# Splitting the second-norm transposes of the sample group by query part, with one list of tail points that all engines follow

A Trainium2 kernel in raw Bass, reviewed for correctness before it was run.

## The reference

~~~python
import math
import jax, jax.numpy as jnp
from jax import lax
import numpy as np
D_MODEL = 1024
BATCH = 1
SEQ = 128
DEPTH = 2
DEC_BATCH = 1
DEC_SEQ = 512
PAST_LEN = 128
GRID_W = 64
N_HEADS = 8
QK_NOPE = 64
QK_ROPE = 32
V_DIM = 64
Q_RANK = 384
KV_RANK = 256
ROPE_BASE = 10000.0
Q_BLOCK = 128
HY_WIDTH = 512
HY_ORDER = 2
HY_BANDS = 16
HY_EMB = 1 + 2 * HY_BANDS
HY_HIDDEN = 64
SHORT_K = 3
P_HEADS = 8
N_KEYS = 128
N_EXPERTS = N_KEYS * N_KEYS
KEY_DIM = 256
KEY_HALF = KEY_DIM // 2
P_TOPK = 16
TOK_BLOCK = 128
IN_COLS = Q_RANK + KV_RANK + QK_ROPE + (HY_ORDER + 1) * HY_WIDTH + 2 * D_MODEL
EPS = 1e-6
kernel_name = 'hybrid_mla_hyena_peer_diffusion_step'
def _rmsnorm(x, g):
    xf = x.astype(jnp.float32)
    y = xf * lax.rsqrt(jnp.mean(xf * xf, axis=-1, keepdims=True) + EPS)
    return (y * g.astype(jnp.float32)).astype(x.dtype)
def _adaln(cvec, w, b):
    m = jax.nn.silu(cvec) @ w + b
    return jnp.split(m[..., None, :], 6, axis=-1)
def _axial_rope(n_tok):
    rows = n_tok // GRID_W
    row = jnp.repeat(jnp.arange(rows, dtype=jnp.float32), GRID_W)
    col = jnp.tile(jnp.arange(GRID_W, dtype=jnp.float32), rows)
    n_freq = QK_ROPE // 4
    inv = 1.0 / (ROPE_BASE ** (jnp.arange(n_freq, dtype=jnp.float32) / n_freq))
    ang = jnp.concatenate([row[:, None] * inv, col[:, None] * inv], axis=-1)
    return jnp.cos(ang), jnp.sin(ang)
def _apply_rope(x, cos, sin):
    half = QK_ROPE // 2
    x1 = x[..., :half].astype(jnp.float32)
    x2 = x[..., half:].astype(jnp.float32)
    return jnp.concatenate([x1 * cos - x2 * sin, x2 * cos + x1 * sin], axis=-1).astype(x.dtype)
def _mla_attend(qn, qr, kn, kr, v):
    B, Lq = qn.shape[0], qn.shape[1]
    nb = Lq // Q_BLOCK
    scale = 1.0 / math.sqrt(QK_NOPE + QK_ROPE)
    qn_b = qn.reshape(B, nb, Q_BLOCK, N_HEADS, QK_NOPE).swapaxes(0, 1)
    qr_b = qr.reshape(B, nb, Q_BLOCK, N_HEADS, QK_ROPE).swapaxes(0, 1)
    def block(args):
        qn_i, qr_i = args
        s = jnp.einsum('bqhd,bkhd->bhqk', qn_i, kn) + jnp.einsum('bqhr,bkr->bhqk', qr_i, kr)
        p = jax.nn.softmax(s.astype(jnp.float32) * scale, axis=-1).astype(v.dtype)
        return jnp.einsum('bhqk,bkhd->bqhd', p, v)
    o = lax.map(block, (qn_b, qr_b))
    return o.swapaxes(0, 1).reshape(B, Lq, N_HEADS * V_DIM)
def _hyena_filters(n_tok, w1, b1, w2, b2, w3, decay):
    f32 = jnp.float32
    t = jnp.arange(n_tok, dtype=f32) / n_tok
    bands = jnp.arange(1, HY_BANDS + 1, dtype=f32)
    ang = 2.0 * math.pi * t[:, None] * bands
    z = jnp.concatenate([t[:, None], jnp.sin(ang), jnp.cos(ang)], axis=-1)
    f = jnp.sin(z @ w1.astype(f32) + b1.astype(f32))
    f = jnp.sin(f @ w2.astype(f32) + b2.astype(f32))
    h = (f @ w3.astype(f32)).reshape(n_tok, HY_ORDER, 2, HY_WIDTH)
    window = jnp.exp(-decay.astype(f32)[None] * t[:, None, None, None])
    return h * window
def _fft_conv(u, h):
    n = u.shape[1]
    uf = jnp.fft.rfft(u, n=2 * n, axis=1)
    hf = jnp.fft.rfft(h, n=2 * n, axis=0)
    return jnp.fft.irfft(uf * hf[None], n=2 * n, axis=1)[:, :n]
def _bidir_long_conv(u, h_fwd, h_bwd, bias):
    fwd = _fft_conv(u, h_fwd)
    bwd = jnp.flip(_fft_conv(jnp.flip(u, axis=1), h_bwd), axis=1)
    return fwd + bwd + u * bias
def _short_conv(x, w, b):
    n = x.shape[1]
    pad = SHORT_K // 2
    xp = jnp.pad(x, ((0, 0), (pad, pad), (0, 0)))
    y = xp[:, 0:n] * w[0]
    for k in range(1, SHORT_K):
        y = y + xp[:, k:k + n] * w[k]
    return y + b
def _hyena(z, conv_w, conv_b, filt, bias):
    z = _short_conv(z, conv_w, conv_b).astype(jnp.float32)
    parts = jnp.split(z, HY_ORDER + 1, axis=-1)
    y = parts[0]
    for o in range(HY_ORDER):
        y = parts[o + 1] * _bidir_long_conv(y, filt[:, o, 0], filt[:, o, 1], bias[o].astype(jnp.float32))
    return y
def _peer(h, wq, sub_keys, u_tab, v_tab):
    B, L, D = h.shape
    T = B * L
    xt = h.reshape(T, D)
    q = (xt @ wq).reshape(T, P_HEADS, 2, KEY_HALF)
    s = jnp.einsum('thpk,hpnk->thpn', q, sub_keys).astype(jnp.float32)
    s1, i1 = lax.top_k(s[:, :, 0], P_TOPK)
    s2, i2 = lax.top_k(s[:, :, 1], P_TOPK)
    cand = (s1[..., :, None] + s2[..., None, :]).reshape(T, P_HEADS, P_TOPK * P_TOPK)
    cidx = (i1[..., :, None] * N_KEYS + i2[..., None, :]).reshape(T, P_HEADS, P_TOPK * P_TOPK)
    top, pos = lax.top_k(cand, P_TOPK)
    idx = jnp.take_along_axis(cidx, pos, axis=-1)
    g = jax.nn.softmax(top, axis=-1).astype(h.dtype)
    nb = T // TOK_BLOCK
    xb = xt.reshape(nb, TOK_BLOCK, D)
    ib = idx.reshape(nb, TOK_BLOCK, P_HEADS, P_TOPK)
    gb = g.reshape(nb, TOK_BLOCK, P_HEADS, P_TOPK)
    def block(args):
        x_i, i_i, g_i = args
        u = jnp.take(u_tab, i_i, axis=0)
        a = jax.nn.gelu(jnp.einsum('td,thkd->thk', x_i, u))
        return jnp.einsum('thk,thkd->td', a * g_i, jnp.take(v_tab, i_i, axis=0))
    out = lax.map(block, (xb, ib, gb))
    return out.reshape(B, L, D)
def _layer(x, mod, lp, rope, ctx):
    shift1, scale1, gate1, shift2, scale2, gate2 = mod
    B, L, _ = x.shape
    h = _rmsnorm(x, lp['norm_mix']) * (1 + scale1) + shift1
    proj = h @ lp['w_in']
    cuts = [Q_RANK, Q_RANK + KV_RANK, Q_RANK + KV_RANK + QK_ROPE,
            Q_RANK + KV_RANK + QK_ROPE + (HY_ORDER + 1) * HY_WIDTH]
    cq, ckv, kr, hy_in, gates = jnp.split(proj, cuts, axis=-1)
    ckv = _rmsnorm(ckv, lp['kv_norm'])
    q = (_rmsnorm(cq, lp['q_norm']) @ lp['w_uq']).reshape(B, L, N_HEADS, QK_NOPE + QK_ROPE)
    qn, qr = q[..., :QK_NOPE], q[..., QK_NOPE:]
    kr_keys = kr
    if rope is not None:
        cos, sin = rope
        qr = _apply_rope(qr, cos[:, None], sin[:, None])
        kr_keys = _apply_rope(kr, cos, sin)
    ckv_keys = ckv
    if ctx is not None:
        ctx_ckv, ctx_kr = ctx
        ckv_keys = jnp.concatenate([ctx_ckv, ckv], axis=1)
        kr_keys = jnp.concatenate([ctx_kr, kr_keys], axis=1)
    kv = (ckv_keys @ lp['w_ukv']).reshape(B, -1, N_HEADS, QK_NOPE + V_DIM)
    attn = _mla_attend(qn, qr, kv[..., :QK_NOPE], kr_keys, kv[..., QK_NOPE:])
    filt = _hyena_filters(L, lp['hy_w1'], lp['hy_b1'], lp['hy_w2'], lp['hy_b2'], lp['hy_w3'], lp['hy_decay'])
    hy = _hyena(hy_in, lp['hy_conv_w'], lp['hy_conv_b'], filt, lp['hy_bias']).astype(x.dtype)
    g_a, g_b = jnp.split(jax.nn.sigmoid(gates), 2, axis=-1)
    merged = g_a * (attn @ lp['w_oa']) + g_b * (hy @ lp['w_ob'])
    x = x + gate1 * (merged @ lp['w_out'])
    h2 = _rmsnorm(x, lp['norm_ffn']) * (1 + scale2) + shift2
    x = x + gate2 * _peer(h2, lp['peer_wq'], lp['peer_keys'], lp['peer_u'], lp['peer_v'])
    return x, ckv, kr
def setup_inputs(seed: int = 0) -> dict:
    key = jax.random.key(seed)
    ks = iter(jax.random.split(key, 40))
    def nrm(shape, s):
        return jax.random.normal(next(ks), shape, jnp.float32) * s
    D = D_MODEL
    return {
        'x_prompt': nrm((BATCH, SEQ, D), 1.0),
        'x_sample': nrm((DEC_BATCH, DEC_SEQ, D), 1.0),
        'cache_ckv': nrm((DEC_BATCH, DEPTH, PAST_LEN, KV_RANK), 1.0),
        'cache_krope': nrm((DEC_BATCH, DEPTH, PAST_LEN, QK_ROPE), 1.0),
        'c': nrm((DEC_BATCH, D), 1.0),
        'c_ctx': nrm((D,), 1.0),
        'w_ada': nrm((DEPTH, D, 6 * D), 0.5 * D ** -0.5),
        'b_ada': nrm((DEPTH, 6 * D), 0.01),
        'norm_mix': 1.0 + nrm((DEPTH, D), 0.02),
        'norm_ffn': 1.0 + nrm((DEPTH, D), 0.02),
        'w_in': nrm((DEPTH, D, IN_COLS), D ** -0.5),
        'q_norm': 1.0 + nrm((DEPTH, Q_RANK), 0.02),
        'kv_norm': 1.0 + nrm((DEPTH, KV_RANK), 0.02),
        'w_uq': nrm((DEPTH, Q_RANK, N_HEADS * (QK_NOPE + QK_ROPE)), Q_RANK ** -0.5),
        'w_ukv': nrm((DEPTH, KV_RANK, N_HEADS * (QK_NOPE + V_DIM)), KV_RANK ** -0.5),
        'w_oa': nrm((DEPTH, N_HEADS * V_DIM, D), (N_HEADS * V_DIM) ** -0.5),
        'w_ob': nrm((DEPTH, HY_WIDTH, D), HY_WIDTH ** -0.5),
        'w_out': nrm((DEPTH, D, D), D ** -0.5),
        'hy_conv_w': nrm((DEPTH, SHORT_K, (HY_ORDER + 1) * HY_WIDTH), SHORT_K ** -0.5),
        'hy_conv_b': nrm((DEPTH, (HY_ORDER + 1) * HY_WIDTH), 0.01),
        'hy_w1': nrm((DEPTH, HY_EMB, HY_HIDDEN), HY_EMB ** -0.5),
        'hy_b1': nrm((DEPTH, HY_HIDDEN), 0.1),
        'hy_w2': nrm((DEPTH, HY_HIDDEN, HY_HIDDEN), HY_HIDDEN ** -0.5),
        'hy_b2': nrm((DEPTH, HY_HIDDEN), 0.1),
        'hy_w3': nrm((DEPTH, HY_HIDDEN, HY_ORDER * 2 * HY_WIDTH), 0.1 * HY_HIDDEN ** -0.5),
        'hy_decay': jax.random.uniform(next(ks), (DEPTH, HY_ORDER, 2, HY_WIDTH), jnp.float32, 1.0, 10.0),
        'hy_bias': nrm((DEPTH, HY_ORDER, HY_WIDTH), 0.1),
        'peer_wq': nrm((DEPTH, D, P_HEADS * KEY_DIM), D ** -0.5),
        'peer_keys': nrm((DEPTH, P_HEADS, 2, N_KEYS, KEY_HALF), KEY_HALF ** -0.5),
        'peer_u': nrm((DEPTH, N_EXPERTS, D), D ** -0.5),
        'peer_v': nrm((DEPTH, N_EXPERTS, D), P_HEADS ** -0.5),
        'final_norm': 1.0 + nrm((D,), 0.02),
    }
def reference(x_prompt, x_sample, cache_ckv, cache_krope, c, c_ctx, w_ada, b_ada, norm_mix, norm_ffn,
              w_in, q_norm, kv_norm, w_uq, w_ukv, w_oa, w_ob, w_out, hy_conv_w, hy_conv_b,
              hy_w1, hy_b1, hy_w2, hy_b2, hy_w3, hy_decay, hy_bias,
              peer_wq, peer_keys, peer_u, peer_v, final_norm):
    rope = _axial_rope(x_sample.shape[1])
    xp, xs = x_prompt, x_sample
    new_ckv, new_kr = [], []
    for l in range(DEPTH):
        lp = {
            'norm_mix': norm_mix[l], 'norm_ffn': norm_ffn[l], 'w_in': w_in[l],
            'q_norm': q_norm[l], 'kv_norm': kv_norm[l], 'w_uq': w_uq[l], 'w_ukv': w_ukv[l],
            'w_oa': w_oa[l], 'w_ob': w_ob[l], 'w_out': w_out[l],
            'hy_conv_w': hy_conv_w[l], 'hy_conv_b': hy_conv_b[l],
            'hy_w1': hy_w1[l], 'hy_b1': hy_b1[l], 'hy_w2': hy_w2[l], 'hy_b2': hy_b2[l], 'hy_w3': hy_w3[l],
            'hy_decay': hy_decay[l], 'hy_bias': hy_bias[l],
            'peer_wq': peer_wq[l], 'peer_keys': peer_keys[l], 'peer_u': peer_u[l], 'peer_v': peer_v[l],
        }
        mod_ctx = _adaln(c_ctx, w_ada[l], b_ada[l])
        xp, ckv_p, kr_p = _layer(xp, mod_ctx, lp, None, None)
        new_ckv.append(ckv_p)
        new_kr.append(kr_p)
        mod_lat = _adaln(c, w_ada[l], b_ada[l])
        xs, _, _ = _layer(xs, mod_lat, lp, rope, (cache_ckv[:, l], cache_krope[:, l]))
    y_prompt = _rmsnorm(xp, final_norm)
    y_sample = _rmsnorm(xs, final_norm)
    state_ckv = jnp.stack(new_ckv, axis=1)
    state_krope = jnp.stack(new_kr, axis=1)
    return (y_prompt, y_sample, state_ckv, state_krope)
_drawn_inputs = setup_inputs
def setup_inputs(seed=0):
    import zlib
    import numpy as np
    out = dict(_drawn_inputs(seed))
    spreads = {}
    factors = {'cache_ckv': 5.988,
     'cache_krope': 8.0,
     'b_ada': 3.922,
     'norm_mix': 2.967,
     'norm_ffn': 4.453,
     'q_norm': 8.0,
     'kv_norm': 2.831,
     'hy_conv_b': 6.536,
     'final_norm': 2.899}
    for name, (base, spread) in spreads.items():
        noise = np.random.default_rng([zlib.crc32(name.encode()), seed]).standard_normal(out[name].shape)
        drawn = base * np.exp(spread * noise) if base else spread * noise
        out[name] = __import__('jax').numpy.asarray(drawn.astype(out[name].dtype))
    for name, factor in factors.items():
        out[name] = (out[name] * factor).astype(out[name].dtype)
    return out
~~~

## The kernel before

This version passed the check below.

Parts that the change does not touch are left out, as marked.

~~~python
import math
from contextlib import ExitStack
from itertools import chain, islice
import concourse.bass as bass
import numpy as np
from concourse import mybir
D, KD = 1024, 8
DEPTH, SEQ, DEC_SEQ, PAST, GRID_W = 2, 128, 512, 128, 64
NH, NOPE, ROPE, VD, QR, KVR = 8, 64, 32, 64, 384, 256
HQ = NOPE + ROPE
HYW, HID, EMB, BANDS = 512, 64, 33, 16
PH, NK, TOPK = 8, 128, 16
NHP = 2 * PH
N_EXPERTS = NK * NK
IN_COLS = QR + KVR + ROPE + 3 * HYW + 2 * D
HY0, GT0 = QR + KVR + ROPE, QR + KVR + ROPE + 3 * HYW
EPS = 1e-6
TILES = (SEQ + DEC_SEQ) // 128
SLOTS = PH * TOPK
NB = 8
HALF = 2
GROUPS = NB // HALF
TOKEN = 4 // HALF
HALVES = SLOTS // HALF
PAIRS = SLOTS // 2
UNITS = 4
STEPS_S = (TILES - 1) * HALVES
TOKENS_S, TOKENS = STEPS_S // TOKEN, HALVES // TOKEN
WIDTHS = [TOPK // (i + 1) for i in range(TOPK)]
NC = sum(WIDTHS)
RUNS = [(0, 1, 16), (1, 1, 8), (2, 1, 5), (3, 1, 4), (4, 1, 3), (5, 3, 2), (8, 8, 1)]
MAGIC = 12582912.0
TWO_PI_HI = 6.28125
TWO_PI_LO = 2.0 * math.pi - TWO_PI_HI
GELU_A, GELU_C = 0.044715, math.sqrt(2.0 / math.pi)
RING = 6144
LOAD_SEMS = 6
ARENA = 16384
EARLY = 2
def products_at(g, c):
    if not g.latent or c > EARLY:
        return [(c, q) for q in range(4)]
    ahead = [(EARLY, 0), (EARLY, 1)]
    return (ahead if c == 0 else []) + ([(c, 3)] if c < EARLY else [(c, 2), (c, 3)])
def gate_products(g):
    return [p for c in range(KD) for p in products_at(g, c)]
def gates_at(g, c, q):
    return gate_products(g).index((c, q)) + 1
def tanhs_at(g, c, q):
    return [p for p in gate_products(g) if p[1] < 2].index((c, q)) + 1
class Group:
    def __init__(self, name):
        self.name, self.latent = name, name == "s"
        self.t0, self.nt, self.nk, self.gi = (1, 4, 5, 1) if self.latent else (0, 1, 1, 0)
        self.T, self.TK = self.nt * 128, self.nk * 128
        self.ckv_banks = -(-2 * self.nk // 4)
        self.kr_banks = -(-self.nk // 4)
        self.k_pieces = ([(h, 1, 0, 4) for h in range(NH)] if self.latent else []) + \
            [(h, 4, self.nk - 1, 1) for h in (0, 4)]
        self.wb = 2
        self.parts = [(0, 1), (1, 4)] if self.latent else [(0, 1)]
        self.ny = 2 if self.latent else self.nt
        if self.latent:
            self.o = dict(xn=0, cqraw=0, kvraw=1536, cqn=2688, ckvn=4224, qT=0, KT=4096, V=9216, prob=11776, probT=13056,
                          attn=14336, cqnT=9216, ckvT=11776, q_tm=13056, rope=14592,
                          hyT=0, Yf=6144, prodm=12288, ub=10240,
                          merged=0, tg=4096, mtmp=6144, rows=8192, dgr=11264, otmp=4096, xn2=11264, junk2=4608,
                          out3=12288, keys=6144, qh=0, best=2048, scr=4096, inline=4608)
        else:
            self.o = dict(xn=0, cqraw=1024, kvraw=1408, cqn=1696, ckvn=2080, qT=3744, KT=4768, V=5792, prob=6304, probT=6560,
# ... lines 71 to 88 left out
        return q % 8 if self.latent else 2 + q % 6
    def totals(self):
        nt, nk, kp, N = self.nt, self.nk, len(self.k_pieces), self.nt * NH
        nc = 3 + self.ckv_banks + self.kr_banks
        return dict(
            ss1=nt, xn=nt, tr1=8, hT1=8, qkv_ps=2 * nt, qkv_raw=2 * nt, ss_qkv=2 * nt, cn=nt, trc=nc, cT=nc, q_ps=nt, q_tm=nt,
            q_rope=nt if self.latent else 0, trq=2 * nt, qT=2 * nt, k_ps=kp, kT=kp, v_ps=nk, v=nk, s_ps=N, smax=N, prob=N,
            trp=N, pT=N, o_ps=N, attn=nt, tra=nt, aT=nt, hyc_ps=12, hyc_mid=12, hyc=12, tru=2 * nt, u=2 * nt,
            **({} if self.latent else dict(f_ps=2, f_red=2, f=2, h_ps=4, win=4, wh=4, sd=2, K_ps=4, K=4, bias0=2)),
            U_ps=2 * self.ny, ub=4 if self.latent else 0, uo=4 if self.latent else 0, Ym=4 if self.latent else 2, Yc=2 * self.ny,
            y_ps=8, y=8, mg_ps=32 - 3 * EARLY * self.latent, **{n: EARLY * self.latent for n in ("ea_th", "ea", "eb_ps", "eb_th")},
            ea_ps=2 * EARLY * self.latent, th=16 - 2 * EARLY * self.latent, mm=8, mg=8, dgr=4, row_ps=8, row=8, out_ps=4 * nt, r2=4 * nt, xadd=4 * nt,
            ss2=nt, h2=nt, tr2=8, hT2=8, **{n: NHP * len(self.parts) for n in ("qh_ps", "qh", "sc_ps", "sc")}, ctx=32 if self.latent else 0,
            state=0 if self.latent else 32)
    def pace(self):
        nt, k = self.nt, self.T / 512
        at = [20 * k] + [10] * nt + [15] + [8] * nt + [8, 10] + [4.5] * (NH * nt) + [10] + [8 * k + 2] * (6 if self.latent else 12)
        if self.latent:
            at += [4] + [8] * 2 + [3.6] * 4 + [8] * 4 + [3.5] * 4 + [10.5] * EARLY + [4] + [3.6] * 4 + [7.5] * EARLY + [3.5] * 4
        else:
            for o in (0, 1):
                at += [25] + [3.6] * 2 + [4, 7] + [3] * 4
        return at + ([20, 6, 8] + [21 * k + 2] * 5 if self.latent else [21 * k + 2] * 8) + [3.5] * (4 * nt) + [20] + ([4.0] * 17 + [7.0] * 17 if self.latent else [7.5 * k + 1] * 17)
GR = [Group("p"), Group("s")]
DENSE = [(layer, g) for layer in range(DEPTH) for g in GR]
ADA_FIRST = 9
ADA_PIECES = DEPTH * 24
def starts():
    out, at = [], {n: 0 for n in GR[0].totals()}
    for _, g in DENSE:
        out.append(dict(at))
        for n, v in g.totals().items():
            at[n] += v
    return out
START = starts()
def weight_loads():
    out = []
    for d, (layer, g) in enumerate(DENSE):
        nt = g.nt
        if d == 0:
            out += [((d, "ada", i), 2048, None, ("ada_ps", i + 1)) for i in range(ADA_FIRST)]
        at = START[d]
        def free(n, v, at=at):
            return n, at[n] + v
        out += [((d, "qc"), KD * QR, None, free("qkv_ps", 2 * nt)), ((d, "kvc"), KD * (KVR + ROPE), None, free("qkv_ps", 2 * nt)),
                ((d, "uq"), 3 * 768, None, free("q_ps", nt)), ((d, "ukv"), 2048, None, free("v_ps", nk_of(g)))]
        hy = [((d, "hy", i), 2048, None, free("hyc_ps", 2 * i + 2)) for i in range(6)]
# ... lines 136 to 170 left out
LOADS = weight_loads()
PLACED = ring_places(LOADS)
TURN = [n for n, load in enumerate(LOADS) if load[0][1] != "keys"]
TURN_OF = {n: i for i, n in enumerate(TURN)}
# ... lines 175 to 197 left out
SLOT, OCCUPIED = expert_slots()
def of_tile(layer, t, who):
    return [n for n in range((t - 1) * SLOTS, t * SLOTS) if SLOT["s", layer, n][2] == who]
def spread(pace, first, steps, end):
    order, done, at, whole = [], 0, 0.0, sum(pace[first:]) * end
    for k, us in enumerate(pace):
        order.append("D")
        if k >= first:
            at += us
            while done < steps and (done + 0.5) * whole / steps <= at:
                order.append("E")
                done += 1
    return order + ["E"] * (steps - done)
PIECES = 8
INLINE = {4: 0}
FILTER_PASSES = 2 * DEPTH
MODULATION_BESIDE = 53
FILTER_POINTS = 3 * DEPTH + 9 * FILTER_PASSES
PAIR_HEADS = 2
def phases():
    first, done, more = ["P"] * ADA_FIRST, 0, ADA_PIECES + 1 - ADA_FIRST
    for k in range(len(GR[0].pace())):
        first.append("P")
        upto = min(more, -(-more * (k + 1) // MODULATION_BESIDE))
        first += ["C"] * (upto - done)
        done = upto
        if 2 <= k < FILTER_POINTS + 2:
            first.append("F")
    out = [("p", 0, first)]
    for layer in range(DEPTH):
        pace = GR[1].pace()
        wq = len(pace) - 2 * (NHP + 1)
        end = sum(pace[:wq]) / sum(pace)
        order = spread(pace, 0 if layer else 5, UNITS * (PAIRS + 1), end - 0.005)
        if layer == 0:
            for k, n in ((4, 1), (3, 2), (2, 2), (1, 3)):
                order[k:k] = ["R0"] * n
        at = [k for k, name in enumerate(order) if name == "D"]
        assert "E" not in order[at[wq + 4]:]
        order = order[:at[wq + 4] + 1]
        order += ["G"] + ["D"] * 4 + ["V", "R1"] + ["D"] * 4 + ["V", "V", "R1"] + ["D"] * 4 + ["V", "V", "R1", "D"]
        more = layer + 1 < DEPTH
        second, between = NHP, [f"R{j}" for j in (2, 3, 4) for _ in range(PIECES)]
        points, given, first, last = (len(GR[0].pace()) if more else 0), 0, TOKENS + 11, TOKENS_S - 10
        for m in range(5, TOKENS_S + 1):
            order.append("V")
            if second:
                order.append("D")
                second -= 1
            elif between and (more or m < TOKENS or m % 3 == 0):
                order.append(between.pop(0))
                if m == first and between:
                    order.append(between.pop(0))
            if m > first and points:
                assert not between
                upto = min(points, -(-points * (m - first) // (last - first)))
                order += ["P"] * (upto - given)
                given = upto
            if more and TOKENS_S - 10 <= m < TOKENS_S - 2:
                order.append("R0")
        assert not between and not second and given == points
        out.append(("z", layer, order))
    return out
PHASES = phases()
def dense_first(order):
    out, at = [], 0
    for name in order:
# ... lines 265 to 273 left out
GROUP_SEMS = list(GR[0].totals())
SHARED_SEMS = """ada_ps arow mod chain lvec lrow lfil lada0 lada1 lada2 x_in ldec0 ldec1 lw3 lkeys arrived top ge gw gw1 top1 ge1 px
 F_in F_w3 F_decay F_ps F_red F_f F_h F_win F_wh F_bias F_sd F_K F_Ko F_Kd spill0 spill1 rest
 load0 load1 load2 load3 load4 load5 v_pe ttr p_small inner th_p sq th_e gated w_ready diag acc acc_read x_done fsq y_done""".split()
def build(nc, I, O):
    f32, u32, i32 = mybir.dt.float32, mybir.dt.uint32, mybir.dt.int32
    ALU, ACT, AX = mybir.AluOpType, mybir.ActivationFunctionType, mybir.AxisListType
    ctx = ExitStack()
    with ctx:
        def sb(name, words, dt=f32, parts=128):
            return ctx.enter_context(nc.sbuf_tensor("sb_" + name, [parts, words], dt))
# ... lines 285 to 315 left out
        ps = ctx.enter_context(nc.psum_tensor("ps", [128, 8, 512], f32))
        psf = ps[:, :, :].rearrange("p b n -> p (b n)")
        def sem(name):
            return ctx.enter_context(nc.semaphore("k_" + name))
        setup, silu, final = (sem(n) for n in ("setup", "silu", "final"))
        Z = {n: sem(n) for n in SHARED_SEMS}
        gath = [sem(f"gath{b}") for b in range(NB)]
        S = {n: sem("g_" + n) for n in GROUP_SEMS}
# ... lines 324 to 332 left out
        class Views:
            def __init__(self, g):
# ... lines 335 to 362 left out
                B = o["best"]
# ... lines 364 to 378 left out
        h2s = keep[:, :].rearrange("p (j d) -> p j d", d=D)
        def h2_of(g, j):
            return h2s[:, j, :] if g.latent else h2p[:, :]
        def best_of_p(layer):
# ... lines 383 to 402 left out
        class Filters:
            CS = gbufs[:, 0:2048]
# ... lines 405 to 413 left out
        spilled = nc.dram_tensor("spectra", [DEPTH, 4, 128, 2048], f32).ap()
# ... lines 415 to 464 left out
        def _(sp):
# ... lines 466 to 493 left out
            for n, (key, words, fixed, _) in enumerate(LOADS):
# ... lines 495 to 511 left out
                if kind == "uq" and g.latent:
                    sp.wait_ge(Z["arrived"], 4 * (layer + 1))
                    v = views["s"]
                    sp.dma_start(v.ckvn[:, 0, :], I["cache_ckv"][layer]).then_inc(S["ctx"], 16)
                    sp.dma_start(krp[:, 0, NOPE:HQ], I["cache_kr"][layer]).then_inc(S["ctx"], 16)
                if kind == "K" and fixed is not None:
                    sp.wait_ge(*(at("y_ps", 4) if key[2] > 1 else at("aT", g.nt)))
# ... lines 519 to 522 left out
                if kind == "keys":
                    if g.latent:
                        sp.wait_ge(*at("mg", KD))
                    else:
                        sp.wait_ge(*at("h2", g.nt))
                for old in PLACED[key][2]:
                    sp.wait_ge(*freed(old))
# ... lines 530 to 534 left out
                if turn >= LOAD_SEMS:
                    sp.wait_ge(*freed(TURN[turn - LOAD_SEMS]))
                sp.dma_start(weights(key, m, rows), src).then_inc(load_sem[turn % LOAD_SEMS], 16)
                if kind == "uq" and not g.latent:
                    v = views["p"]
# ... lines 540 to 547 left out
                if kind == "dft":
                    sp.wait_ge(*at("Yc", g.ny))
                    filter_loads(d, 1)
            sp.wait_ge(S["qh_ps"], START[-1]["qh_ps"] + 2 * NHP)
            sp.dma_start(hT[:, 0:D], I["final_norm"].partition_broadcast(128)).then_inc(final, 16)
            for t in range(TILES):
                sp.wait_ge(Z["y_done"], t + 1)
# ... lines 555 to 557 left out
        def _(pe):
# ... lines 559 to 599 left out
            def dense(d):
# ... lines 601 to 613 left out
                wq, wkv = weights((d, "qc"), QR), weights((d, "kvc"), KVR + ROPE)
                pe.wait_ge(*at("hT1", KD))
                for j in range(nt):
                    for i, (w, cn) in enumerate(((wq, QR), (wkv, KVR + ROPE))):
# ... lines 618 to 624 left out
                if g.latent:
                    pe.wait_ge(*at("ctx", 32))
                n = 0
                for c in range(3):
# ... lines 629 to 696 left out
                pe.wait_ge(*at("qT", 2 * nt))
                pe.wait_ge(*at("kT", len(g.k_pieces)))
                pe.wait_ge(*at("cT", 3 + g.ckv_banks + g.kr_banks))
                pe.wait_ge(*at("v", g.nk))
                N = nt * NH
# ... lines 702 to 738 left out
                def filters(o, part):
                    pe.wait_ge(Z["lw3"], 32 * (2 * layer + o + 1))
                    for i in part:
                        i += o * 2
                        claim(g.lo(i), *at("wh", i + 1))
                        pe.matmul(ps[:, g.lo(i), :], v.f2T, v.w3[:, (i % 2) * HYW:(i % 2 + 1) * HYW],
                                  start=True, stop=True).then_inc(s["h_ps"], 1)
                def short_convolution(blocks):
                    for i in blocks:
                        pe.wait_ge(*loaded((d, "hy", i)))
# ... lines 749 to 875 left out
                for c in range(KD):
# ... lines 877 to 899 left out
                                      start=True, stop=True).then_inc(s["row_ps"], 1)
                    yield
                pe.wait_ge(*at("mg", KD))
                for q in range(4 * nt):
                    j, i = q // 4, q % 4
                    pe.wait_ge(*loaded((d, "out", i)))
                    w = weights((d, "out", i), 256)
                    claim(g.out_bank(q), *at("r2", q + 1))
                    for k in range(KD):
                        m = pe.matmul(ps[:, g.out_bank(q), 0:256], v.merged[:, k, j * 128:j * 128 + 128], w[:, k, :], start=(k == 0), stop=(k == 7))
                    m.then_inc(s["out_ps"], 1)
                    yield
                pe.wait_ge(*at("h2", nt))
                for c in range(KD):
                    claim(g.lo(c), *at("hT2", c + 1))
                    for j in range(nt):
                        m = pe.transpose(ps[:, g.lo(c), j * 128:j * 128 + 128], h2_of(g, j)[:, c * 128:c * 128 + 128], ident[:, :])
                    m.then_inc(s["tr2"], 1)
                yield
                pe.wait_ge(*at("hT2", KD))
                for p, (j0, j1) in enumerate(g.parts):
                    kind, w0, w1 = ("wq", "wr")[p], j0 * 128, j1 * 128
                    for i in range(NHP + 1):
                        n = NHP * p + i
                        if i < NHP:
                            pe.wait_ge(*loaded((d, kind, i // 2)))
                            w = weights((d, kind, i // 2), 256)
                            b = 4 + i % 2
                            claim(b, *at("qh", n + 1))
                            for k in range(KD):
                                m = pe.matmul(ps[:, b, 0:w1 - w0], w[:, k, (i % 2) * 128:(i % 2) * 128 + 128], v.hT[:, k, w0:w1], start=(k == 0), stop=(k == 7))
                            m.then_inc(s["qh_ps"], 1)
                        if i >= 1:
                            if n == 1:
                                pe.wait_ge(*loaded((d, "keys")))
                            kt = weights((d, "keys"), NK, NHP)
                            pe.wait_ge(*at("qh", n))
                            b = 6 + (i - 1) % 2
                            claim(b, *at("sc", n))
                            for j in range(j1 - j0):
                                m = pe.matmul(ps[:, b, j * 128:j * 128 + 128], v.qh[:, (i - 1) % 4, j * 128:j * 128 + 128], kt[:, i - 1, :],
                                              start=True, stop=True)
                            m.then_inc(s["sc_ps"], 1)
                        yield
            def spectra():
                pe.wait_ge(Z["F_in"], 16 * 5)
                for f in range(FILTER_PASSES):
                    layer, o = f // 2, f % 2
                    if o == 0:
                        claim(0, Z["F_red"], f + 1)
                        pe.matmul(ps[0:HID, 0, :], Filters.fw1[:, layer, :], Filters.zT, start=True, stop=True).then_inc(Z["F_ps"], 1)
                        yield
                        pe.wait_ge(Z["F_f"], f + 1)
                        claim(1, Z["F_red"], f + 2)
                        pe.matmul(ps[0:HID, 1, :], Filters.fw2[:, layer, :], Filters.f1T, start=True, stop=True).then_inc(Z["F_ps"], 1)
                        yield
# ... lines 956 to 1002 left out
        def _(act):
# ... lines 1004 to 1016 left out
            def dense(d):
# ... lines 1018 to 1034 left out
                for j in range(nt):
                    for i, (dst, w, sq) in enumerate(((v.cqraw, QR, QR), (v.kvraw, KVR + ROPE, KVR))):
                        n = 2 * j + i
                        act.wait_ge(*at("qkv_ps", n + 1))
                        act.activation(dst[:, j, 0:w], ps[:, g.lo(n), 0:w], ACT.Copy).then_inc(s["qkv_raw"], 1)
                        if n:
                            act.wait_ge(*at("ss_qkv", n))
# ... lines 1042 to 1044 left out
                for c in range(3):
                    act.wait_ge(*at("trc", n + 1))
                    act.activation(v.cqnT[:, c, 0:T], ps[:, g.hi(n), 0:T], ACT.Copy).then_inc(s["cT"], 1)
                    n += 1
                for q in range(g.ckv_banks):
                    w = (min(4 * q + 4, 2 * g.nk) - 4 * q) * 128
                    act.wait_ge(*at("trc", n + 1))
                    act.activation(v.ckvT[:, q * 512:q * 512 + w], ps[:, g.hi(n), 0:w], ACT.Copy).then_inc(s["cT"], 1)
                    n += 1
                for q in range(g.kr_banks):
                    w = (min(4 * q + 4, g.nk) - 4 * q) * 128
                    act.wait_ge(*at("trc", n + 1))
                    src = ps[NOPE:HQ, g.hi(n):g.hi(n) + 1, 0:w].to_broadcast([ROPE, NH, w])
                    act.activation(v.KT[NOPE:HQ, :, q * 512:q * 512 + w], src, ACT.Copy).then_inc(s["cT"], 1)
                    n += 1
                yield
# ... lines 1061 to 1069 left out
                for kt in range(g.nk):
                    act.wait_ge(*at("v_ps", kt + 1))
                    act.activation(v.V[:, kt, :], ps[:, g.hi(kt), :], ACT.Copy).then_inc(s["v"], 1)
                yield
                def turned(i):
                    act.wait_ge(*at("trp", i + 1))
                    if i >= 2:
                        act.wait_ge(*at("o_ps", i - 1))
                    act.activation(v.probT[:, i % 2, 0:g.TK], psf[:, 4 * 512:4 * 512 + g.TK], ACT.Copy).then_inc(s["pT"], 1)
                for i in range(nt * NH):
                    act.wait_ge(*at("smax", i + 1))
# ... lines 1081 to 1089 left out
                for j in range(nt):
                    act.wait_ge(*at("tra", j + 1))
                    act.activation(v.attnT[:, :, j * 128:j * 128 + 128], ps[:, g.lo(j), :].rearrange("p (c t) -> p c t", c=4), ACT.Copy).then_inc(s["aT"], 1)
                yield
                act.wait_ge(Z["lrow"], 48 * (layer + 1))
                if not g.latent:
                    act.wait_ge(*at("state", 32))
                def windows(o, part):
                    for i in part:
# ... lines 1099 to 1101 left out
                        act.activation(v.win[:, i % 2, :], v.decay[:, i % 2, :], ACT.Exp, scale=negt[:, 0:1]).then_inc(s["win"], 1)
                def short_convolution(blocks):
                    for m in blocks:
                        act.wait_ge(*at("hyc_ps", m + 1))
# ... lines 1106 to 1116 left out
                for o in (0, 1):
                    if not g.latent:
# ... lines 1119 to 1123 left out
                        for i in (2 * o, 2 * o + 1):
                            act.wait_ge(*at("K_ps", i + 1))
                            act.activation(v.Kf[:, i % 2, 0, :], ps[:, g.hi(i), :], ACT.Copy).then_inc(s["K"], 1)
                            yield
                    for j in range(nt):
                        act.wait_ge(*at("tru", o * nt + j + 1))
                        act.activation(v.u_tm[:, j, :], ps[:, g.lo(j), :], ACT.Copy).then_inc(s["u"], 1)
                    yield
                    if g.latent and o == 0:
                        yield from short_convolution((6, 7))
                    if g.latent:
                        for kc in (0, 1):
# ... lines 1136 to 1138 left out
                            act.activation(v.ub[kc][:, 3, :], ps[:, b + 1, :], ACT.Copy)
                            act.activation(v.ub[kc][:, 2, :], ps[:, b + 3, :], ACT.Copy).then_inc(s["uo"], 1)
                            yield
                        if o:
# ... lines 1143 to 1158 left out
                for c in range(KD):
# ... lines 1160 to 1168 left out
                    if c < 4:
                        for q in (0, 1):
                            act.wait_ge(*at("row_ps", 2 * c + q + 1))
                            dst = v.rows[:, c, q * 512:q * 512 + 512] if c < 3 else g2[:, g.gi, q * 512:q * 512 + 512]
                            act.activation(dst, ps[:, g.merge_bank(c + 1, q), :], ACT.Copy).then_inc(s["row"], 1)
                    yield
                for q in range(4 * nt):
                    if q % 4 == 3:
                        j = q // 4
                        act.wait_ge(*at("xadd", 4 * j + 4))
                        if j:
                            act.wait_ge(*at("ss2", j))
                        act.activation(v.junk2, x[:, g.t0 + j, :], ACT.Square, accum_out=st[:, j:j + 1]).then_inc(s["ss2"], 1)
                    yield
                for c in range(KD):
                    act.wait_ge(*at("tr2", c + 1))
                    act.activation(v.hT[:, c, 0:T], ps[:, g.lo(c), 0:T], ACT.Copy).then_inc(s["hT2"], 1)
                yield
                for p, (j0, j1) in enumerate(g.parts):
                    w = (j1 - j0) * 128
                    for i in range(NHP + 1):
                        n = NHP * p + i
                        if i < NHP:
                            act.wait_ge(*at("qh_ps", n + 1))
                            if n >= 4:
                                act.wait_ge(*at("sc_ps", n - 3))
                            act.activation(v.qh[:, i % 4, 0:w], ps[:, 4 + i % 2, 0:w], ACT.Copy).then_inc(s["qh"], 1)
                        if g.latent and p == 0 and i - 1 in INLINE:
                            pair_weights(layer, INLINE[i - 1])
                        yield
            def spectra():
                for f in range(FILTER_PASSES):
                    if f % 2 == 0:
                        for i, dst in enumerate((Filters.f1T, Filters.f2T)):
                            act.wait_ge(Z["F_red"], f + i + 1)
                            act.activation(dst, Filters.ftmp[:, 2, :], ACT.Sin).then_inc(Z["F_f"], 1)
                            yield
                        yield
                    act.wait_ge(Z["F_decay"], 16 * (f + 1))
                    if f == 0:
                        act.wait_ge(Z["rest"], 16 * 5)
                    for i in range(8):
# ... lines 1211 to 1217 left out
                    for n in range(4):
# ... lines 1219 to 1221 left out
                        act.wait_ge(Z["F_K"], 4 * f + n + 1)
                        act.activation(Filters.K4[kc][:, 2 + r, :], ps[:, 1, :], ACT.Copy).then_inc(Z["F_Ko"], 1)
                        yield
            def expert_step(group, layer):
# ... lines 1226 to 1249 left out
                def squares(t):
                    act.wait_ge(Z["x_done"], t + 1)
                    if t:
                        act.wait_ge(Z["fsq"], t)
                    act.activation(hT[:, D:2 * D], x[:, t, :], ACT.Square, accum_out=st[:, t:t + 1]).then_inc(Z["fsq"], 1)
                for m in range(STEPS_S):
                    t, h = 1 + m // HALVES, m % HALVES
                    q = (m % GROUPS) * HALF
                    weights_of_step(m, q)
                    for i in range(HALF - by_vector(layer, m)):
                        if m >= GROUPS:
                            act.wait_ge(Z["v_pe"], SLOT["s", layer, (m - GROUPS) * HALF + i][3])
                        act.activation(dge[:, q + i, :], ident[:, :], ACT.Copy, scale=dw[:, q + i:q + i + 1]).then_inc(Z["diag"], 1)
                    if layer == DEPTH - 1 and t > 1 and h == 2:
                        if t == 2:
# ... lines 1265 to 1290 left out
        def _(dve):
# ... lines 1292 to 1305 left out
            def mean(cols, n, width):
                link(dve.tensor_scalar(st[:, cols:cols + n], st[:, cols:cols + n], 1.0 / width, EPS, ALU.mult, ALU.add))
            def scaled(layer, i, c0):
                nrm = lvec[:, layer, 48 + 8 * i:56 + 8 * i].unsqueeze(2).to_broadcast([128, 8, 2])
                dve.scalar_tensor_tensor(out=folds[layer][:, i, :, :], in0=mods[layer][:, c0:c0 + 8, :], scalar=1.0, in1=nrm,
                                         op0=ALU.add, op1=ALU.mult).then_inc(Z["mod"], 1)
            def biased(layer, c0, c1, done):
                part = mods[layer][:, c0:c1, :]
                bias = lvec[:, layer, c0:c1].unsqueeze(2).to_broadcast([128, c1 - c0, 2])
# ... lines 1315 to 1346 left out
            def spectra():
                for f in range(FILTER_PASSES):
# ... lines 1349 to 1369 left out
                    for n in range(4):
# ... lines 1371 to 1374 left out
                        first, second = (even, odd) if r == 0 else (odd, even)
                        dve.tensor_tensor(odd, first, second, ALU.subtract).then_inc(Z["F_Kd"], 1)
                        yield
            def dense(d):
# ... lines 1379 to 1474 left out
                dve.wait_ge(Z["lfil"], 48 * (layer + 1))
                def short_convolution(blocks):
                    for m in blocks:
                        b = g.hi(m)
# ... lines 1479 to 1584 left out
                def second_norm(j):
                    dve.wait_ge(*at("ss2", j + 1))
                    mean(j, 1, D)
                    rsqrt(j, 1, 32 + j)
                    link(dve.scalar_tensor_tensor(out=v.xn2, in0=x[:, g.t0 + j, :], scalar=st[:, 32 + j:33 + j], in1=v.rows[:, 1, :],
                                                  op0=ALU.mult, op1=ALU.mult))
                    dve.tensor_tensor(h2_of(g, j), v.xn2, v.rows[:, 2, :], ALU.add).then_inc(s["h2"], 1)
                for q in range(4 * nt):
                    i = q % 4
# ... lines 1594 to 1607 left out
                def best_sixteen(p, i):
                    j0, j1 = g.parts[p]
                    tiles, n = range(j0, j1), NHP * p + i + 1
                    dve.wait_ge(*at("sc_ps", n))
                    src = {j: ps[:, 6 + i % 2, (j - j0) * 128:(j - j0) * 128 + 128] for j in tiles}
                    for j in tiles:
                        m = dve.max(s16[j][:, i, 0:8], src[j])
                    link(m)
                    for j in tiles:
                        dve.match_replace(scr[:, j, :], s16[j][:, i, 0:8], src[j], -3.0e38)
                    for j in tiles:
                        m = dve.max_index(i16[j].bitcast(u32)[:, i, 0:8], s16[j][:, i, 0:8], src[j])
                    m.then_inc(s["sc"], 1)
                    dve.wait_ge(*at("sc", n))
                    for j in tiles:
                        m = dve.max(s16[j][:, i, 8:16], scr[:, j, :])
                    link(m)
                    for j in tiles:
                        m = dve.max_index(i16[j].bitcast(u32)[:, i, 8:16], s16[j][:, i, 8:16], scr[:, j, :])
                    link(m)
                for p in range(len(g.parts)):
                    for i in range(NHP + 1):
                        if i >= 1:
                            best_sixteen(p, i - 1)
                        if g.latent and p == 0 and i in INLINE:
                            route_heads(layer, INLINE[i])
                        yield
            def candidates(s16, i16, mem, heads):
                cand, cidx, i16f = mem["cand"], mem["cidx"], mem["i16f"]
                link(dve.tensor_copy(i16f, i16.bitcast(u32)))
                v4 = i16f.rearrange("p (h v) k -> p h v k", v=2)
                link(dve.tensor_scalar(v4[:, :, 0, :], v4[:, :, 0, :], float(NK), None, ALU.mult))
                w4 = s16.rearrange("p (h v) k -> p h v k", v=2)
                at = 0
                for i0, n, w in RUNS:
                    for src, dst in ((w4, cand), (v4, cidx)):
                        out = dst[:, :, at:at + n * w].rearrange("p h (n w) -> p h n w", w=w)
                        m = dve.tensor_tensor(out, src[:, :, 0, i0:i0 + n].unsqueeze(3).to_broadcast([128, heads, n, w]),
                                              src[:, :, 1, 0:w].unsqueeze(2).to_broadcast([128, heads, n, w]), ALU.add)
# ... lines 1647 to 1668 left out
            FULL = [128, 16, NC]
# ... lines 1670 to 1724 left out
            def first_gathers(layer):
                yield
            def dot(group, layer, n, q, h2):
                b, used, _, _ = SLOT[group, layer, n]
                dve.wait_ge(gath[b], 16 * used)
# ... lines 1730 to 1732 left out
            def gelu_argument(q, n, gates):
# ... lines 1734 to 1740 left out
                smalls[0] += 1
            def add_value(group, layer, n, q, first):
                b = SLOT[group, layer, n][0]
                if added[0]:
# ... lines 1745 to 1836 left out
            dve.scalar_tensor_tensor(out=cth[:, :], in0=cth[:, :], scalar=1.0, in1=cfm[:, :], op0=ALU.add, op1=ALU.mult).then_inc(silu, 1)
            dve.tensor_reduce(sel[:, :], ident[:, :].rearrange("p (j m) -> p m j", j=4)[:, 0:2, :], AX.X, ALU.add).then_inc(silu, 1)
            dve.wait_ge(silu, 5)
            dve.tensor_scalar(cond[:, :, 0:2], cth[:, :].rearrange("p (k g) -> p k g", g=2), 0.5, None, ALU.mult).then_inc(silu, 1)
            follow(dve, dense, expert_step, route, first_gathers, spectra, modulation)
        @block.gpsimd
        def _(pool):
            def dense(d):
# ... lines 1845 to 1862 left out
                for o in (0, 1):
# ... lines 1864 to 1879 left out
                    for _ in range(4 + (EARLY if g.latent and o == 0 else 0)):
                        yield
                for c in range(KD):
                    pool.wait_ge(*at("mm", c + 1))
                    one, two = (v.mtmp[:, 2 * (c % 2) + i, 0:T] for i in (0, 1))
                    if g.latent and c < EARLY:
                        one = v.early[:, c, :]
                    pool.tensor_tensor(v.merged[:, c, 0:T], one, two, ALU.add).then_inc(s["mg"], 1)
                    yield
                for q in range(4 * nt):
                    i, j = q % 4, q // 4
                    pool.wait_ge(*at("r2", q + 1))
                    xv = x[:, g.t0 + j, i * 256:i * 256 + 256]
                    pool.tensor_tensor(xv, xv, v.otmp[:, q % 2, :], ALU.add).then_inc(s["xadd"], 1)
                    yield
                for _ in range(1 + (NHP + 1) * len(g.parts)):
                    yield
            def filter_loads(f):
                layer, o = f // 2, f % 2
                pool.dma_start(Filters.w3, I["hy_w3"][layer][:, o * 1024:(o + 1) * 1024]).then_inc(Z["F_w3"], 16)
                pool.dma_start(Filters.hyb, I["hy_bias"][layer][:, o * HYW:(o + 1) * HYW]).then_inc(Z["F_w3"], 16)
                pool.dma_start(Filters.decay_flat, I["decay"][f].partition_broadcast(128)).then_inc(Z["F_decay"], 16)
            def spectra():
                for f in range(FILTER_PASSES):
                    if f % 2 == 0:
                        for _ in range(3):
                            yield
                    for tc in range(4):
# ... lines 1908 to 1935 left out
            def gather(group, layer, n):
# ... lines 1937 to 1941 left out
                else:
# ... lines 1943 to 1947 left out
                    if n == 4:
                        pool.wait_ge(S["h2"], START[2 * layer + 1]["h2"] + 4)
                    col = n + SLOTS
                if (group, layer, n) in OCCUPIED:
# ... lines 1952 to 2003 left out
EVEN_ODD = np.concatenate([np.arange(0, DEC_SEQ, 2), np.arange(1, DEC_SEQ, 2)])
def constants():
# ... lines 2006 to 2024 left out
    out["iota"] = np.tile(np.arange(NC), (128, 1))
# ... lines 2026 to 2030 left out
    CS, M = (np.stack([np.cos(w * (tt + s)), np.sin(w * (tt + s))]) for s in (0.0, 0.5))
# ... lines 2032 to 2038 left out
def kernel(**inputs):
# ... lines 2040 to 2066 left out
    I = {k[3:]: nc.dram_tensor(k, a.shape, mybir.dt.from_np(a.dtype), kind="ExternalInput").ap()
         for k, a in arr.items()}
    O = {k: nc.dram_tensor("out_" + k, s, mybir.dt.float32, kind="ExternalOutput").ap()
# ... lines 2070 to 2076 left out
~~~

## The change

The query products of the first sample tile need only that tile's normalised rows, so the transposes into `hT` are split. Tile 0 is turned after the output points with a wait for its own `h2` alone, and tiles 1 to 3 are turned after six query points. `tail_points` gives PE, ACT, DVE and Pool one common list of output, turn and query points, and `turnings` groups the transposes into PSUM banks. Semaphore totals, the pace table and the phase order are adjusted for the extra point.

~~~diff
--- before.py
+++ after.py
@@ -47,8 +47,20 @@
 def gates_at(g, c, q):
     return gate_products(g).index((c, q)) + 1
 def tanhs_at(g, c, q):
     return [p for p in gate_products(g) if p[1] < 2].index((c, q)) + 1
+def tail_points(g):
+    first = [("query", 0, i) for i in range(NHP + 1)]
+    out = [("out", q // 4, q % 4) for q in range(4 * g.nt)] + [("turn", 0, 0)]
+    if not g.latent:
+        return out + first
+    return out + first[0:6] + [("turn", 1, 0)] + first[6:] + [("query", 1, i) for i in range(NHP + 1)]
+def turnings(g, p):
+    j0, j1 = g.parts[p]
+    blocks, w = [(c, j) for c in range(KD) for j in range(j0, j1)], 4 if j1 - j0 == 1 and g.latent else j1 - j0
+    return [blocks[k:k + w] for k in range(0, len(blocks), w)]
+def turned_before(g, p):
+    return sum(len(turnings(g, k)) for k in range(p))
 class Group:
     def __init__(self, name):
         self.name, self.latent = name, name == "s"
         self.t0, self.nt, self.nk, self.gi = (1, 4, 5, 1) if self.latent else (0, 1, 1, 0)
@@ -97,9 +109,9 @@
             **({} if self.latent else dict(f_ps=2, f_red=2, f=2, h_ps=4, win=4, wh=4, sd=2, K_ps=4, K=4, bias0=2)),
             U_ps=2 * self.ny, ub=4 if self.latent else 0, uo=4 if self.latent else 0, Ym=4 if self.latent else 2, Yc=2 * self.ny,
             y_ps=8, y=8, mg_ps=32 - 3 * EARLY * self.latent, **{n: EARLY * self.latent for n in ("ea_th", "ea", "eb_ps", "eb_th")},
             ea_ps=2 * EARLY * self.latent, th=16 - 2 * EARLY * self.latent, mm=8, mg=8, dgr=4, row_ps=8, row=8, out_ps=4 * nt, r2=4 * nt, xadd=4 * nt,
-            ss2=nt, h2=nt, tr2=8, hT2=8, **{n: NHP * len(self.parts) for n in ("qh_ps", "qh", "sc_ps", "sc")}, ctx=32 if self.latent else 0,
+            ss2=nt, h2=nt, tr2=turned_before(self, len(self.parts)), hT2=turned_before(self, len(self.parts)), **{n: NHP * len(self.parts) for n in ("qh_ps", "qh", "sc_ps", "sc")}, ctx=32 if self.latent else 0,
             state=0 if self.latent else 32)
     def pace(self):
         nt, k = self.nt, self.T / 512
         at = [20 * k] + [10] * nt + [15] + [8] * nt + [8, 10] + [4.5] * (NH * nt) + [10] + [8 * k + 2] * (6 if self.latent else 12)
@@ -107,9 +119,10 @@
             at += [4] + [8] * 2 + [3.6] * 4 + [8] * 4 + [3.5] * 4 + [10.5] * EARLY + [4] + [3.6] * 4 + [7.5] * EARLY + [3.5] * 4
         else:
             for o in (0, 1):
                 at += [25] + [3.6] * 2 + [4, 7] + [3] * 4
-        return at + ([20, 6, 8] + [21 * k + 2] * 5 if self.latent else [21 * k + 2] * 8) + [3.5] * (4 * nt) + [20] + ([4.0] * 17 + [7.0] * 17 if self.latent else [7.5 * k + 1] * 17)
+        return at + ([20, 6, 8] + [21 * k + 2] * 5 if self.latent else [21 * k + 2] * 8) + \
+            [{"out": 3.5, "turn": 4 if self.latent else 20, "query": 7.5 * k + 1 if not self.latent else (4.0, 7.0, 0, 0)[w[1]]}[w[0]] for w in tail_points(self)]
 GR = [Group("p"), Group("s")]
 DENSE = [(layer, g) for layer in range(DEPTH) for g in GR]
 ADA_FIRST = 9
 ADA_PIECES = DEPTH * 24
@@ -225,18 +238,18 @@
             first.append("F")
     out = [("p", 0, first)]
     for layer in range(DEPTH):
         pace = GR[1].pace()
-        wq = len(pace) - 2 * (NHP + 1)
+        wq = len(pace) - 2 * (NHP + 1) - 1
         end = sum(pace[:wq]) / sum(pace)
         order = spread(pace, 0 if layer else 5, UNITS * (PAIRS + 1), end - 0.005)
         if layer == 0:
             for k, n in ((4, 1), (3, 2), (2, 2), (1, 3)):
                 order[k:k] = ["R0"] * n
         at = [k for k, name in enumerate(order) if name == "D"]
         assert "E" not in order[at[wq + 4]:]
         order = order[:at[wq + 4] + 1]
-        order += ["G"] + ["D"] * 4 + ["V", "R1"] + ["D"] * 4 + ["V", "V", "R1"] + ["D"] * 4 + ["V", "V", "R1", "D"]
+        order += ["G"] + ["D"] * 5 + ["V", "R1"] + ["D"] * 4 + ["V", "V", "R1"] + ["D"] * 4 + ["V", "V", "R1", "D"]
         more = layer + 1 < DEPTH
         second, between = NHP, [f"R{j}" for j in (2, 3, 4) for _ in range(PIECES)]
         points, given, first, last = (len(GR[0].pace()) if more else 0), 0, TOKENS + 11, TOKENS_S - 10
         for m in range(5, TOKENS_S + 1):
@@ -908,20 +921,25 @@
                     for k in range(KD):
                         m = pe.matmul(ps[:, g.out_bank(q), 0:256], v.merged[:, k, j * 128:j * 128 + 128], w[:, k, :], start=(k == 0), stop=(k == 7))
                     m.then_inc(s["out_ps"], 1)
                     yield
-                pe.wait_ge(*at("h2", nt))
-                for c in range(KD):
-                    claim(g.lo(c), *at("hT2", c + 1))
-                    for j in range(nt):
-                        m = pe.transpose(ps[:, g.lo(c), j * 128:j * 128 + 128], h2_of(g, j)[:, c * 128:c * 128 + 128], ident[:, :])
-                    m.then_inc(s["tr2"], 1)
-                yield
-                pe.wait_ge(*at("hT2", KD))
-                for p, (j0, j1) in enumerate(g.parts):
-                    kind, w0, w1 = ("wq", "wr")[p], j0 * 128, j1 * 128
-                    for i in range(NHP + 1):
+                def turn(p):
+                    pe.wait_ge(*at("h2", g.parts[p][1]))
+                    for n, blocks in enumerate(turnings(g, p)):
+                        b = g.lo(n)
+                        claim(b, *at("hT2", turned_before(g, p) + n + 1))
+                        for k, (c, j) in enumerate(blocks):
+                            m = pe.transpose(ps[:, b, k * 128:k * 128 + 128], h2_of(g, j)[:, c * 128:c * 128 + 128], ident[:, :])
+                        m.then_inc(s["tr2"], 1)
+                for what, p, i in tail_points(g)[4 * nt:]:
+                    if what == "turn":
+                        turn(p)
+                    else:
+                        j0, j1 = g.parts[p]
+                        kind, w0, w1 = ("wq", "wr")[p], j0 * 128, j1 * 128
                         n = NHP * p + i
+                        if i == 0:
+                            pe.wait_ge(*at("hT2", turned_before(g, p + 1)))
                         if i < NHP:
                             pe.wait_ge(*loaded((d, kind, i // 2)))
                             w = weights((d, kind, i // 2), 256)
                             b = 4 + i % 2
@@ -939,9 +957,9 @@
                             for j in range(j1 - j0):
                                 m = pe.matmul(ps[:, b, j * 128:j * 128 + 128], v.qh[:, (i - 1) % 4, j * 128:j * 128 + 128], kt[:, i - 1, :],
                                               start=True, stop=True)
                             m.then_inc(s["sc_ps"], 1)
-                        yield
+                    yield
             def spectra():
                 pe.wait_ge(Z["F_in"], 16 * 5)
                 for f in range(FILTER_PASSES):
                     layer, o = f // 2, f % 2
@@ -1179,24 +1197,27 @@
                         if j:
                             act.wait_ge(*at("ss2", j))
                         act.activation(v.junk2, x[:, g.t0 + j, :], ACT.Square, accum_out=st[:, j:j + 1]).then_inc(s["ss2"], 1)
                     yield
-                for c in range(KD):
-                    act.wait_ge(*at("tr2", c + 1))
-                    act.activation(v.hT[:, c, 0:T], ps[:, g.lo(c), 0:T], ACT.Copy).then_inc(s["hT2"], 1)
-                yield
-                for p, (j0, j1) in enumerate(g.parts):
-                    w = (j1 - j0) * 128
-                    for i in range(NHP + 1):
-                        n = NHP * p + i
+                def turned(p):
+                    for n, blocks in enumerate(turnings(g, p)):
+                        act.wait_ge(*at("tr2", turned_before(g, p) + n + 1))
+                        (c0, j0), (c1, j1) = blocks[0], blocks[-1]
+                        act.activation(v.hT[:, c0:c1 + 1, j0 * 128:j1 * 128 + 128],
+                                       ps[:, g.lo(n), 0:len(blocks) * 128].rearrange("p (c t) -> p c t", c=c1 + 1 - c0), ACT.Copy).then_inc(s["hT2"], 1)
+                for what, p, i in tail_points(g)[4 * nt:]:
+                    if what == "turn":
+                        turned(p)
+                    else:
+                        w, n = (g.parts[p][1] - g.parts[p][0]) * 128, NHP * p + i
                         if i < NHP:
                             act.wait_ge(*at("qh_ps", n + 1))
                             if n >= 4:
                                 act.wait_ge(*at("sc_ps", n - 3))
                             act.activation(v.qh[:, i % 4, 0:w], ps[:, 4 + i % 2, 0:w], ACT.Copy).then_inc(s["qh"], 1)
                         if g.latent and p == 0 and i - 1 in INLINE:
                             pair_weights(layer, INLINE[i - 1])
-                        yield
+                    yield
             def spectra():
                 for f in range(FILTER_PASSES):
                     if f % 2 == 0:
                         for i, dst in enumerate((Filters.f1T, Filters.f2T)):
@@ -1624,15 +1645,15 @@
                     link(m)
                     for j in tiles:
                         m = dve.max_index(i16[j].bitcast(u32)[:, i, 8:16], s16[j][:, i, 8:16], scr[:, j, :])
                     link(m)
-                for p in range(len(g.parts)):
-                    for i in range(NHP + 1):
+                for what, p, i in tail_points(g)[4 * nt + 1:]:
+                    if what == "query":
                         if i >= 1:
                             best_sixteen(p, i - 1)
                         if g.latent and p == 0 and i in INLINE:
                             route_heads(layer, INLINE[i])
-                        yield
+                    yield
             def candidates(s16, i16, mem, heads):
                 cand, cidx, i16f = mem["cand"], mem["cidx"], mem["i16f"]
                 link(dve.tensor_copy(i16f, i16.bitcast(u32)))
                 v4 = i16f.rearrange("p (h v) k -> p h v k", v=2)
@@ -1891,9 +1912,9 @@
                     pool.wait_ge(*at("r2", q + 1))
                     xv = x[:, g.t0 + j, i * 256:i * 256 + 256]
                     pool.tensor_tensor(xv, xv, v.otmp[:, q % 2, :], ALU.add).then_inc(s["xadd"], 1)
                     yield
-                for _ in range(1 + (NHP + 1) * len(g.parts)):
+                for _ in tail_points(g)[4 * nt:]:
                     yield
             def filter_loads(f):
                 layer, o = f // 2, f % 2
                 pool.dma_start(Filters.w3, I["hy_w3"][layer][:, o * 1024:(o + 1) * 1024]).then_inc(Z["F_w3"], 16)
~~~

## The check

The check is the build for the chip, then a run in the instruction-level simulator with its race detector on. The run must end, and the outputs must be finite and agree with the reference within bounds. The ways it can end:

A. it passes
B. a data race: two accesses to the same memory (SBUF, PSUM or DRAM) that nothing orders, a PSUM bank conflict among them
C. a semaphore race: a wait that different increments can meet, or an increment or clear that is not ordered with a wait and can change what the wait sees
D. deadlock or hang: instructions wait on each other for ever, whether the build finds the cycle, the simulator stops, or the run times out
E. NaN or inf turns up in an output or on the way
F. wrong values: finite, but they differ from the reference by more than the check allows
G. a read of memory that was never written or still holds another tile's data, or an access out of bounds
H. the build refuses the kernel: no space, an operand or instruction that the hardware rules do not allow, or a check of the builder such as low-precision accumulation
I. the chip stops the program with an error

## The review, before the run

**Points and yields.** For the sample group `tail_points` gives 16 out, turn 0, queries 0–5, turn 1, queries 6–16 and 17 queries of part 1, which is 52. PE and ACT yield 16 times and then once per entry of `[4 * nt:]`. DVE has one point for the last norm and then takes `[4 * nt + 1:]`. Pool iterates `[4 * nt:]`. All agree with `pace()`. The tuple `(4.0, 7.0, 0, 0)[w[1]]` is evaluated for out points too, where `w[1]` reaches 3, which is in range.

**Phase order.** `wq = len(pace) - 35` is still the first query. The order keeps `wq + 5` D points, then adds 5+4+4+1 and 16, which totals `len(pace)`. The sample pace sums to about 888, with 697 before the queries. In layer 0 the last E falls after point `wq + 1`, so the assertion on `at[wq + 4]` holds. In layer 1 the last E falls earlier still.

**Semaphore counts.** Part 0 has 8 blocks in groups of four, giving 2 turnings. Part 1 has 24 blocks in threes, giving 8. `tr2` and `hT2` total 10 through `turned_before`, so `START` follows. PE waits for `hT2` 2 before part 0 and 10 before part 1. The prompt group keeps 8 turnings of one block and a wait for 8. No visible wait still uses `KD` for `hT2`.

**h2.** PE now waits for `h2` 1 before turn 0 and 4 before turn 1, which are exactly the tiles it reads. DVE still finishes every `second_norm` before `best_sixteen`. So `scr` over `otmp`, and `inline` over `junk2`, remain ordered through `xadd`, `ss2` and DVE's own order.

**Arena.** `qh` at 0 and `best` at 2048 overlie `merged`. Their writers wait for `qh_ps` or `sc_ps`, which PE raises after every output product. The last norm may now run beside early queries. It uses `rows` (8192–11264) and `xn2` (11264–12288), clear of `qh`, and `keys` occupies 6144–8192.

**hT.** ACT writes columns 128:512 of one `c` in turn 1, while PE queries 6–16 read columns 0:128. These are disjoint contiguous runs. The older contents were last read by PE products issued before the transposes that raise `tr2`.

**Shapes.** Part 0 copies [128,4,128] from a 512-word bank, and part 1 copies [128,1,384] into `128:512`. Block order within a bank matches the destination. One bank is never exceeded.

**PSUM banks.** Every turning calls `claim(b, *at("hT2", ...))`, so reuse waits for the copy of the former owner. The doubtful place is the expert products (V), whose PE code is not shown. In PE's own order four V steps now come before the `hT2` 10 wait at query (1,0). Even if they make no claim, the order is closed. The first V comes after query 8. At query 7 PE waits for `qh` 7, and ACT raises that after `turned(1)` in its own order. ACT has therefore read all the turn 1 banks before any V product writes.

**Deadlock.** At point 5 ACT does `qh` 5 and `pair_weights`, which depends on DVE's route at point 4, hence on scores PE has already issued. Then comes `turned(1)`. PE's turn 1 waits for `h2` 4, which DVE finished before its queries. At every common point, waits reach back only to earlier points or across that same point, so there is likely no cycle, as long as the waits across one point close none.

**Names.** ACT's second `def turned(p)` rebinds the attention helper `turned(i)`, but only once the generator has passed the attention loop. Locals inside `turn` and `turned` shadow nothing needed later.

**Numerics.** Values and summation order in each product are the same as before.

**Least trust.** Unshown code that might rely on "queries have begun, so all of `h2` and `hT2` is done", chiefly the PE expert steps and the load waits.

Chances: A 88%, B 4%, C 1%, D 3%, E 0.5%, F 1.5%, G 1%, H 0.8%, I 0.2%.

Forecast: A.

## The result

The version passed the check. It also gave the right result on a Trainium2 chip.

## Which parts matter

Each of these was run through the same check:

- the change without its part at lines 238 to 924 (from `order += ["G"] + ["D"] * 4 + ["V", "R1"] + ["D"] * 4 + ["V", "V", "R1"`) of the kernel before: was refused by the build ("StopIteration:  /   line 2087, in kernel: build(nc, I, O) /   line 570, in build: @block.tensor")
- the change without its part at lines 943 to 1190 (from `yield`) of the kernel before: was refused by the build ("StopIteration:  /   line 2089, in kernel: build(nc, I, O) /   line 570, in build: @block.tensor")

## Why

The version passed, so each hazard below was closed in this program. The two runs with a part left out concern one thing only: the number of points PE yields. The ordering arguments after that rest on the printed code and on the pass. Both runs stopped in the build, so no run tried the program with a wait removed.

**Points per engine.** The prompt tail has 4 output points, 1 turn and 17 queries, which is 22. The sample tail has 16, then 1, 6, 1, 11 and 17, which is 52. The tail of `pace()` is built from `tail_points`, and PE yields once per tail entry, for turns and queries through the outdented `yield`.

Leaving out the part from line 943 puts that `yield` back inside the `else`, so a turn does not yield. The prompt's PE tail then has 21 points against 22, and the build stopped with `StopIteration` in `@block.tensor`. That run also restored ACT's old transposes and loop header, but the stop came in PE's block.

Leaving out the part from line 238 restores PE's old loop header, while the outdented `yield` now runs once per part. The prompt tail then has 4+1+1 = 6 points, and the build stopped the same way. That run also restored the shorter `order`, so it does not show what that line does alone. By count, the order needs `wq + 5` points, then 5+4+4+1, then 16. With `wq` at `len(pace) - 35`, this is the whole list.

**Counts of `tr2` and `hT2`.** In the sample group part 0 has 8 blocks in fours, so 2 turnings. Part 1 has 24 in threes, so 8. Both totals are 10, taken from `turned_before`. PE waits at `if i == 0:` for 2 and then for 10, and the prompt keeps 8. A total left at 8 would have shifted `START` for later groups, so their waits could pass early (not run).

**Reading `h2`.** `pe.wait_ge(*at("h2", g.parts[p][1]))` waits for 1 before tile 0 is turned and for 4 before tiles 1 to 3. With a wait for 1 in both turns, the order for tiles 1 to 3 would have rested on what the queries before turn 1 wait for, such as the `claim` on `sc`, whose body is not printed (not run).

**`hT` in use during turn 1.** ACT's destination `j0 * 128:j1 * 128 + 128` is columns 128 to 511 in part 1. Part 0's queries read `w0:w1`, which is 0 to 127. Within a bank the block order is c first, then j, which matches the `(c t)` rearrangement: four blocks of one tile, or three tiles of one c.

**Arena overlays.** The old wait for all of `h2` also put every query result after the last norm. Now `qh` (0 to 2048) overlies `merged`, but its writer waits for `qh_ps`, which PE raises after its last output product. The norm's `rows` (8192 to 11264) and `xn2` (11264 to 12288) lie clear of `qh`. DVE's writes over `otmp` and `junk2` follow its own waits for `ss2`, which in turn follows `xadd`.

**PSUM.** Each turning calls `claim(b, *at("hT2", ...))` with its own release count. The first V step comes after query 8. PE passes query 7 only after `qh` 7, which ACT raises after `turned(1)` in its own order.

**Not settled.** The bodies of `claim`, `lo`, `freed` and the expert steps are left out in whole or in part, as are the ring loads' release rules. Whether any single new wait is needed, and whether the change is faster, no run shows.

## On a chip

A simulator pass leaves open the chip's real timing. The check's race detector does look for PSUM bank conflicts; on the chip, engines meeting in one bank and quadrant are, by the Trainium skill's page "PSUM — Partial Sum Buffer", neither arbitrated nor stalled, and the meeting raises an error and can give wrong data. Here the version also gave the right result on a Trainium2 chip; its speed and its behaviour over repeated runs are not shown.

## The review in hindsight

The forecast was right. The step that decided it was to count points engine by engine before anything else. The two runs with a part left out then failed on exactly that count, both in `@block.tensor`. The second half of the work was to ask what the old wait for all of `h2` had protected besides `h2` itself, and to close `hT`, `qh` and the norm's rows one by one, with offsets or with an order that another wait gives.

The fallback for the V steps was also sound. It did not rest on an unseen `claim`, but on PE's wait for `qh` 7 and ACT's own order after `turned(1)`.

"DVE still finishes every `second_norm` before `best_sixteen`" is right but given without its ground, as the body of that output loop (lines 1594 to 1607) is left out. The ground is in the printed code: `second_norm` is local to `dense`, and nothing printed there after line 1607 calls it, so its calls stand before the query loop. The count agrees: the old DVE tail loop gave 34 points of 51, so 17 stand before it, one more than the output points. The review uses this fact both for the arena and for the absence of a deadlock, and could have named that ground. The place named for least trust was the fitting one.

## What to carry to other kernels

Where several engines walk one shared schedule through generators, count the yields of each engine for each group against the schedule; one missing yield in the smaller group already stopped the build here. When one wait on a whole buffer is split into waits per part, recompute every total and every later wait from the same function, and list what else the old wait protected: buffers that overlie it, columns of the same tile, banks. Check both shapes of the group, since the same code runs with one part and with two.
